# A change to a kernel

A Trainium2 kernel in raw Bass. Each change is traced through the code before it is run; then its result is given, and at the end why.

## The inputs

From the reference program:

~~~python
D_MODEL = 1024
BATCH = 1
SEQ = 1024
DEPTH = 2
DEC_BATCH = 1
DEC_SEQ = 32
PAST_LEN = 1024
CHUNK = 64
HEAD_DIM = 64
A_HEADS = 8
A_KV = 2
A_GROUP = A_HEADS // A_KV
IDX_HEADS = 4
IDX_DIM = 64
IDX_SCALE = (IDX_DIM ** -0.5) * (IDX_HEADS ** -0.5)
TOPK_MAX = 256
Q_BLOCK = 128
B_HEADS = 4
B_KV = 1
B_GROUP = B_HEADS // B_KV
WINDOW = 128
WIN_CHUNKS = WINDOW // CHUNK
M_HEADS = 4
N_MEM = 256
ROPE_THETA = 10000.0
EPS = 1e-6
A_W = A_HEADS * HEAD_DIM
B_W = B_HEADS * HEAD_DIM
M_W = M_HEADS * HEAD_DIM
MIX_W = A_W + B_W + M_W
IN_WIDTHS = (A_W, A_KV * HEAD_DIM, A_KV * HEAD_DIM, IDX_HEADS * IDX_DIM, IDX_DIM, IDX_HEADS,
             B_W, B_KV * HEAD_DIM, B_KV * HEAD_DIM, M_W, MIX_W)
IN_W = sum(IN_WIDTHS)
kernel_name = "hybrid_stream_dsa_swa_sink_mem_step"
_drawn_inputs = setup_inputs
def setup_inputs(seed: int = 0) -> dict:
    key = jax.random.key(seed)
    ks = jax.random.split(key, 18)
    f32 = jnp.float32
    nrm = lambda k, shape, scale: (jax.random.normal(k, shape, f32) * scale).astype(f32)
    return {
        "x_prompt": nrm(ks[0], (BATCH, SEQ, D_MODEL), 1.0),
        "x_sample": nrm(ks[1], (DEC_BATCH, DEC_SEQ, D_MODEL), 1.0),
        "mem_prompt": nrm(ks[2], (BATCH, N_MEM, D_MODEL), 1.0),
        "cache_a_k": nrm(ks[3], (DEPTH, DEC_BATCH, PAST_LEN, A_KV, HEAD_DIM), 1.0),
        "cache_a_v": nrm(ks[4], (DEPTH, DEC_BATCH, PAST_LEN, A_KV, HEAD_DIM), 1.0),
        "cache_idx_k": nrm(ks[5], (DEPTH, DEC_BATCH, PAST_LEN, IDX_DIM), 1.0),
        "cache_swa_k": nrm(ks[6], (DEPTH, DEC_BATCH, WINDOW, B_KV, HEAD_DIM), 1.0),
        "cache_swa_v": nrm(ks[7], (DEPTH, DEC_BATCH, WINDOW, B_KV, HEAD_DIM), 1.0),
        "cache_mem_k": nrm(ks[8], (DEPTH, DEC_BATCH, N_MEM, M_HEADS, HEAD_DIM), 1.0),
        "cache_mem_v": nrm(ks[9], (DEPTH, DEC_BATCH, N_MEM, M_HEADS, HEAD_DIM), 1.0),
        "g_norm": 1.0 + nrm(ks[10], (DEPTH, D_MODEL), 0.01),
        "w_in": nrm(ks[11], (DEPTH, D_MODEL, IN_W), D_MODEL ** -0.5),
        "sink": nrm(ks[12], (DEPTH, B_HEADS), 0.5),
        "g_mem": 1.0 + nrm(ks[13], (DEPTH, D_MODEL), 0.01),
        "w_mem_kv": nrm(ks[14], (DEPTH, D_MODEL, 2 * M_W), D_MODEL ** -0.5),
        "w_out": nrm(ks[15], (DEPTH, MIX_W, D_MODEL), MIX_W ** -0.5),
        "g_final": 1.0 + nrm(ks[16], (D_MODEL,), 0.01),
    }
def setup_inputs(seed=0):
    import zlib
    import numpy as np
    out = dict(_drawn_inputs(seed))
    spreads = {}
    factors = {'g_norm': 5.248, 'sink': 8.0, 'g_mem': 5.55, 'g_final': 5.716}
    for name, (base, spread) in spreads.items():
        noise = np.random.default_rng([zlib.crc32(name.encode()), seed]).standard_normal(out[name].shape)
        drawn = base * np.exp(spread * noise) if base else spread * noise
        out[name] = __import__('jax').numpy.asarray(drawn.astype(out[name].dtype))
    for name, factor in factors.items():
        out[name] = (out[name] * factor).astype(out[name].dtype)
    return out
~~~

## The kernel

This version passes the check below. Parts that the changes do not touch are left out, as marked.

~~~python
from contextlib import ExitStack
import concourse.bass as bass
from concourse import mybir
ALU = mybir.AluOpType
ACT = mybir.ActivationFunctionType
F32 = mybir.dt.float32
BF16 = mybir.dt.bfloat16
U32 = mybir.dt.uint32
I32 = mybir.dt.int32
AX_X = mybir.AxisListType.X
P = 128
D_MODEL = 1024
KD = D_MODEL // P
SEQ, DEC, PAST, N_MEM, DEPTH = 1024, 32, 1024, 256, 2
CHUNK, HD = 64, 64
NT = SEQ // P
SMP = NT
TILES = NT + 1
NTOK = SEQ + DEC
ROWS = [P] * NT + [DEC]
A_HEADS, A_KV, IDX_HEADS, B_HEADS, M_HEADS = 8, 2, 4, 4, 4
TOPK = min(256, SEQ // 4)
assert TOPK == min(256, (PAST + DEC) // 4)
SM_SCALE = HD ** -0.5
IDX_SCALE = HD ** -0.5 * IDX_HEADS ** -0.5
EPS = 1e-6
NEG = -3.0e38
C_AQ, C_AK, C_AV, C_IQ, C_IK, C_IW, C_BQ, C_BK, C_BV, C_MQ, C_GATE, C_END = (
    0, 512, 640, 768, 1024, 1088, 1092, 1348, 1412, 1476, 1732, 2756)
R_IQ, R_AK, R_IK, R_BQ, R_BK, R_END = 0, 256, 384, 512, 768, 896
NKEYS = [P * (t + 1) for t in range(NT)] + [PAST + DEC]
KEY_OFF = [sum(NKEYS[:t]) for t in range(TILES + 1)]
SEARCHED = [t for t in range(TILES) if NKEYS[t] > TOPK]
NS = len(SEARCHED)
SLOT = [0, 2, 1, 3]
SAMPLE_PARTS = {"KEYS": [(0, 0, 256), (0, 256, 512), (1, 0, 196), (1, 196, 452)],
                "QUERIES": [(0, 0, 256), (0, 256, 512), (1, 0, 256)]}
NORMS = TILES + N_MEM // P
# ... lines 39 to 45 left out
    t, kind, _ = item
# ... lines 47 to 70 left out
    at, early = [[] for _ in range(last[len(ITEMS) - 1] + 1)], []
    for i in range(1, len(ITEMS)):
        units, before = score_steps(i), buffer_of(i)[1]
# ... lines 74 to 80 left out
def attention_steps():
# ... lines 82 to 84 left out
        for i, _ in groups:
# ... lines 86 to 103 left out
        t, kind, kv = ITEMS[q[1]]
# ... lines 105 to 116 left out
    steps, waiting, mixes = [("EXTRA",)] + early, [], []
    for b, groups in enumerate(plan):
        steps += out[b] + masks[b] + [("ADD",) + s[1:] for s in out[b]]
        steps += scores[b]
        for i, g in groups:
            if ITEMS[i][0] == 0 and g == 0:
                steps.append(("DIVIDE", i))
            steps.append(("PT", i, g))
        steps += mixes
        mixes = []
        for s in products(plan[b - 1]) if b else []:
            (mixes if s[0] == "MIX" and s[2] else steps).append(s)
# ... lines 129 to 135 stand in the diff
        if last == "PT" != s[0]:
            order += scores
            scores = []
        if s[0] == "QK" and s[1]:
# ... lines 140 to 144 left out
def buffer_of(i):
    same = [n for n, it in enumerate(ITEMS) if (it[1] == "A") == (ITEMS[i][1] == "A")]
    at = same.index(i)
    return at % 2, same[at - 2] if at >= 2 else None
# ... lines 149 to 155 stand in the diff
        if t:
            steps.append(("KEYS_T", t - 1))
        steps += index[2:3]
        if t >= TILES - CACHE_GROUPS:
            steps.append(("CACHE", t - TILES + CACHE_GROUPS))
# ... lines 161 to 180 left out
def numbered(steps):
    score, turn, att = {}, {}, {}
# ... lines 183 to 195 left out
ITEMS = item_list()
# ... lines 197 to 208 left out
def turn_use(step, q=0):
    return TURN_USE[step + (("q", q),)]
def hybrid_stream_kernel(nc, x_prompt, x_sample, mem_prompt, cache_a_k, cache_a_v, cache_idx_k,
# ... lines 212 to 215 left out
    with ExitStack() as ctx:
        def sb(name, shape, dt=F32):
            return ctx.enter_context(nc.sbuf_tensor(name, shape, dt))
        first_sem = []
        def sem(name):
            s = ctx.enter_context(nc.semaphore(name))
            first_sem.append(s)
            return s
# ... lines 224 to 228 left out
        rope_sb = sb("rope_sb", [P, TILES, 128])
        window_mask = sb("window_mask", [P, 2 * P])
        no_mask = sb("no_mask", [P, 2 * P])
# ... lines 232 to 238 stand in the diff
        hT = sb("hT", [P, KD * NTOK])
        hT_v = hT[:, :].rearrange("p (k n) -> p k n", k=KD)
        prob_a = [hT[:, 4224 * b:4224 * (b + 1)] for b in range(2)]
        w_slot = [sb(f"w_slot{i}", [P, KD, 512]) for i in range(2)]
        query_mem = sb("query_mem", [P, 4 * NTOK])
# ... lines 244 to 257 left out
        bias = sb("bias", [P, KEY_OFF[TILES]])
# ... lines 259 to 263 left out
        x_sb = [g[:, 0:D_MODEL] for g in gate_raw]
        mem_wk = w_slot[1][:, :, 256:512]
        mem_wv = [x[:, :].rearrange("p (k n) -> p k n", k=4) for x in x_sb]
        prob_bm = [sb(f"prob_bm{b}", [P, 4 * 256]) for b in range(2)]
        work = sb("work", [P, 7744])
        relu_sb = [work[:, 1056 * b:1056 * (b + 1)] for b in range(2)]
        prob_t = [work[:, 2112 + 512 * b:2624 + 512 * b] for b in range(3)] + [sb("prob_t3", [P, 512])[:, :]]
# ... lines 271 to 276 stand in the diff
        index_relu = [prob_bm[b][:, :] for b in range(2)]
        signs = [work[:, 3648 + 528 * c:4176 + 528 * c].bitcast(BF16) for c in range(len(BY_ACT))]
        cache_k_sb = work[:, 3648:4672].rearrange("p (b n) -> p b n", b=NT)
        cache_i_sb = work[:, 4672:5696].rearrange("p (b n) -> p b n", b=NT)
        cache_w_sb = work[:, 5696:5824]
# ... lines 282 to 288 left out
        sink_arg = [sb(f"sink_arg{b}", [P, B_HEADS]) for b in range(2)]
        inv_sum = [sb(f"inv_sum{b}", [P, 32]) for b in range(2)]
        inv_turned = [[sb(f"inv_turned{b}_{bm}", [P, 32]) for bm in range(2)] for b in range(2)]
        norm_sb = sb("norm_sb", [P, KD, P])
        top = [sb(f"top{b}", [P, 8]) for b in range(4)]
        neg_top = [sb(f"neg_top{b}", [P, 4]) for b in range(4)]
        found, bit, trial, flips, kept = (sb(n, [P, NS], U32) for n in ("found", "bit", "trial", "flips", "kept"))
# ... lines 296 to 302 stand in the diff
        x_loaded = [sem(f"x_loaded{b}") for b in range(2)]
# ... lines 304 to 306 left out
        w_loaded = [sem(f"w_loaded{i}") for i in range(2)]
# ... lines 308 to 310 left out
        square_done = sem("square_done")
        mean_done = sem("mean_done")
        rstd_done = sem("rstd_done")
        x_normed = sem("x_normed")
# ... lines 315 to 351 left out
        def scores_taken(eng, step):
            u = SCORE_USE[step]
            eng.wait_ge(score_free[u % 2], u // 2 + 1)
        def turn_made(eng, step, q=0):
            eng.wait_ge(turn_full, turn_use(step, q) + 1)
        def turn_taken(eng, step, q=0):
            g = turn_use(step, q)
            eng.wait_ge(turn_free[g % 2], g // 2 + 1)
        def probs_written(eng, i, j):
            eng.wait_ge(prob_done, QK_DONE.index((i, j)) + 1)
# ... lines 362 to 375 left out
        def x_rows(t, layer=DEPTH):
            if layer == 0:
                return x_prompt[0, t * P:(t + 1) * P, :] if t < SMP else x_sample[0]
            return x_dram[t * P:t * P + ROWS[t], :]
        def x_parts(t, layer=DEPTH):
            if t < SMP:
                return [(x_sb[t % 2][:, :], x_rows(t, layer))]
            return [(x_sb[t % 2][DEC * j:DEC * (j + 1), 0:256], x_rows(t, layer)[:, 256 * j:256 * (j + 1)])
                    for j in range(4)]
        def rope_rows(ops, eng, x, w, heads, r, t, seq, before, done):
# ... lines 386 to 390 left out
            ops.tensor_tensor(w[:, :, 0:half], x[:, :, half:HD], table(HD, HD + half), ALU.mult).then_inc(seq, 1)
            ops.tensor_tensor(w[:, :, half:HD], x[:, :, 0:half], table(HD + half, 2 * HD), ALU.mult
                              ).then_inc(seq, 1)
            eng.wait_ge(seq, before + 2)
# ... lines 395 to 415 stand in the diff
                for i, t in enumerate(SEARCHED):
                    nc.gpsimd.memset(quota[:, i:i + 1], float(2 * TOPK - NKEYS[t]) if t in BY_ACT else float(TOPK))
                nc.gpsimd.memset(window_mask[:, :], 0.0).then_inc(start_made, 1)
                pool.wait_ge(start_made, 2)
                nc.gpsimd.affine_select(out=ident[:, :], in_=ident[:, :], compare_op=ALU.not_equal, fill=1.0,
                                        base=0, pattern=[[-1, P]], channel_multiplier=1).then_inc(start_made, 1)
                pool.wait_ge(start_made, 3)
                nc.gpsimd.memset(window_mask[0:CHUNK, 2 * P - CHUNK:], NEG).then_inc(start_made, 1)
# ... lines 424 to 429 stand in the diff
                def _(sp):
                    def w_cols(slot, c0, c1):
                        sp.dma_start(w_slot[slot][:, :, 0:c1 - c0],
# ... lines 433 to 457 stand in the diff
                        sp.dma_start(cache_i_sb[:, :, HD * c:HD * (c + 1)],
                                     cache_idx_k[layer, 0].rearrange("(b p) d -> p b d", p=P)
                                     ).then_inc(cache_loaded, 16)
                        sp.dma_start(cache_w_sb[:, HD * c:HD * (c + 1)],
                                     cache_swa_k[layer, 0].rearrange("p h d -> p (h d)")).then_inc(cache_loaded, 16)
                    sp.dma_start(cache_m_sb, cache_mem_k[layer, 0].rearrange(rows, p=P)).then_inc(cache_loaded, 16)
                    def kv_store(t):
# ... lines 465 to 469 left out
                        at = slice(t * P, (t + 1) * P) if t < SMP else slice(0, DEC)
                        sp.dma_start(a_k[layer, 0, at].rearrange(flat), k[0:r, R_AK:R_AK + P]).then_inc(done, 16)
                        sp.dma_start(a_v[layer, 0, at].rearrange(flat), a_v_sb[0:r, t if t < SMP else NT + 8, :]
                                     ).then_inc(done, 16)
                        sp.dma_start(i_k[layer, 0, at], k[0:r, R_IK:R_IK + HD]).then_inc(done, 16)
                        if t >= NT - 1:
                            b_k, b_v = (p_swa_k, p_swa_v) if t < SMP else (s_swa_k, s_swa_v)
                            at = slice(0, P) if t < SMP else slice(P - DEC, P)
                            sp.dma_start(b_k[layer, 0, at].rearrange(flat), k[0:r, R_BK:R_BK + HD]).then_inc(done, 16)
                            sp.dma_start(b_v[layer, 0, at].rearrange(flat),
                                         b_v_sb[0:r, t if t < SMP else NT + 1, :]).then_inc(done, 16)
# ... lines 481 to 499 left out
                    sp.dma_start(s_swa_k[layer, 0, 0:P - DEC], cache_swa_k[layer, 0, DEC:P]).then_inc(mem_stored, 16)
                    sp.dma_start(s_swa_v[layer, 0, 0:P - DEC], cache_swa_v[layer, 0, DEC:P]).then_inc(mem_stored, 16)
# ... lines 502 to 537 left out
                    def tile_load(t):
                        if t < 2:
                            for b in range(2):
                                sp.wait_ge(gate_stored[b], 16 * sum(gate_stores(f) for f in range(b, KD, 2)))
# ... lines 542 to 544 left out
                        for tile, rows in x_parts(t, layer):
                            sp.dma_start(tile, rows).then_inc(x_loaded[t % 2], 16)
# ... lines 547 to 549 left out
                    def norm_turn(t, bm):
# ... lines 551 to 558 left out
                        for u in range(2):
                            src = rows[4 * u:4 * u + 4, :].rearrange("(a k) q -> a k q", a=1)
                            sp.dma_start(norm_sb[HD * u:HD * (u + 1), 4 * bm:4 * bm + 4, 0:r],
                                         src.broadcast_to([HD, 4, r])).then_inc(norm_loaded[bm], 16)
# ... lines 563 to 570 left out
                    for t in range(1, TILES):
                        norm_turn(t, 1)
                        norm_turn(t, 0)
# ... lines 574 to 580 stand in the diff
                    sp.wait_ge(mem_stored, 16 * 6)
                @block.tensor
                def _(pe):
# ... lines 584 to 588 left out
                    def turn(step, q, blocks, pitch=P):
                        g = turn_use(step, q)
                        if g >= 2:
                            pe.wait_ge(turn_free[g % 2], g // 2)
                        flat = turn_ps[g % 2].rearrange("p k n -> p (k n)")
                        for i, src in enumerate(blocks):
                            r, c = src.shape[0], src.shape[1]
                            last = nc.tensor.transpose(flat[0:c, pitch * i:pitch * i + r], src, ident[0:r, 0:r])
                        last.then_inc(turn_full, 1)
# ... lines 598 to 604 left out
                    def project(out, cols, lhs, w, done=None):
                        for k in range(KD):
                            last = nc.tensor.matmul(out[:, 0:cols], lhs(k), w[:, k, 0:cols],
                                                    start=(k == 0), stop=(k == KD - 1))
                        return last
                    for step in STEPS:
                        kind = step[0]
# ... lines 612 to 620 stand in the diff
                                pe.wait_ge(cache_loaded, 16 * 6)
                            if c < 4:
# ... lines 623 to 629 left out
                        elif kind == "MEM":
# ... lines 631 to 634 left out
                            out, lhs = score_buffer(step), lambda k: memhT[:, k, m * P:(m + 1) * P]
# ... lines 636 to 640 left out
                        elif kind == "MEM_T":
                            m = step[1]
                            scores_taken(pe, ("MEM", m))
                            turn(step, 0, [mem_k_sb[m][:, P * j:P * (j + 1)] for j in range(2)])
                        elif kind in ("KEYS", "QUERIES"):
                            t = step[1]
# ... lines 647 to 663 stand in the diff
                            f = step[1]
                            if f == 0:
# ... lines 666 to 672 stand in the diff
                            for c, o in enumerate(gate_banks(f)):
                                for k in range(KD):
                                    last = nc.tensor.matmul(o, w[:, k, :], hT_v[:, k, THIRD * c:THIRD * (c + 1)],
                                                            start=(k == 0), stop=(k == KD - 1))
# ... lines 677 to 803 left out
                def _(act):
# ... lines 805 to 813 left out
                    for step in scalar_order(STEPS):
                        kind = step[0]
                        if kind == "COUNT":
                            counted += 1
                            act.wait_ge(trial_ready, counted)
                            for c, t in enumerate(BY_ACT):
                                r, i = ROWS[t], SEARCHED.index(t)
                                ins = nc.scalar.activation(signs[c][0:r, 0:NKEYS[t]], bias[0:r, KEY_OFF[t]:KEY_OFF[t + 1]],
                                                           ACT.Sign, bias=neg_trial[0:r, i:i + 1],
                                                           accum_out=count[0:r, i:i + 1])
                            ins.then_inc(act_counted, 1)
# ... lines 825 to 833 stand in the diff
                            c = step[1]
                            bank, free = turned(step)
                            if c < 4:
                                dst = akT if c < 2 else ikT
                                dst = dst[:, SEQ + 512 * (c % 2):SEQ + 512 * (c % 2 + 1)].rearrange("p (g n) -> p g n", g=4)
# ... lines 839 to 841 left out
                            else:
                                ins = nc.scalar.copy(bkT[:, SEQ:SEQ + P], bank[:, 0, :])
                            ins.then_inc(free, 1)
                        elif kind == "MEM":
# ... lines 846 to 852 stand in the diff
                        elif kind == "MEM_T":
# ... lines 854 to 859 stand in the diff
                            ps, free = scores(step)
# ... lines 861 to 863 left out
                            second = 512 - C_IK
                            def put(dst, c0, c1):
                                if t == SMP:
                                    slot, at = (0, c0 - C_AK) if c1 <= C_IK else (1, c0 - C_IK)
# ... lines 868 to 870 left out
                                c0, c1 = (c0 - C_AK, c1 - C_AK) if c1 <= C_IK else (c0 + second, c1 + second)
# ... lines 872 to 933 left out
                        elif kind == "QK":
# ... lines 935 to 940 left out
                            act.wait_ge(neg_top_done, QK_DONE.index((i, j)) + 1)
                            if what == "A":
                                pair = j // chunks_of(i)
                                for u in range(A_KV):
                                    head, neg = 2 * u + pair, neg_b[0:r, 2 * pair + u:2 * pair + u + 1]
                                    p, col = prob[0:r, 1056 * head:1056 * head + NKEYS[t]], sum_cols(i, head)
                                    ins = nc.scalar.activation(p, p, ACT.Exp, bias=neg, scale=SM_SCALE,
                                                               accum_out=sums[t % 2][0:r, col:col + 1])
# ... lines 949 to 953 left out
                            for slot in range(4):
                                at, col = slice(256 * slot, 256 * slot + w), sum_cols(i, slot)
                                ins = nc.scalar.activation(prob[0:r, at], prob[0:r, at],
                                                           ACT.Exp, bias=neg_b[0:r, slot:slot + 1], scale=SM_SCALE,
                                                           accum_out=sums[t % 2][0:r, col:col + 1])
# ... lines 959 to 967 left out
                @block.gpsimd
                def _(pool):
                    for step in STEPS:
                        kind = step[0]
# ... lines 972 to 990 stand in the diff
                            pool.wait_ge(gate_loaded[t % 2], 16 * (t // 2 + 1))
                            pool.wait_ge(norm_loaded[bm], 32 * t)
                            nc.gpsimd.tensor_tensor(gate_sb[t % 2][:, k, 0:r], gate_sb[t % 2][:, k, 0:r],
                                                    norm_sb[:, k, 0:r], ALU.mult).then_inc(gate_scaled[bm], 1)
                @block.vector
                def _(dve):
# ... lines 997 to 1062 left out
                    def search_step(i, before, base, per_step):
# ... lines 1064 to 1072 left out
                        for c, t in enumerate(SEARCHED):
                            if t not in BY_ACT:
                                linked(nc.vector.tensor_scalar(tie_a[0:ROWS[t], 0:NKEYS[t]], scored(c),
                                                               value[0:ROWS[t], c:c + 1], None, ALU.is_ge, ALU.add,
                                                               accum_out=count[0:ROWS[t], c:c + 1]))
# ... lines 1078 to 1085 left out
                    for step in STEPS:
                        kind = step[0]
# ... lines 1088 to 1101 stand in the diff
                                       memhT[:, 4 * q:4 * q + 4, (n - TILES) * P:(n - TILES + 1) * P])
                                g = gamma[:, int(n >= TILES), 4 * q:4 * q + 4].rearrange("p (k a) -> p k a", a=1)
                                nc.vector.tensor_tensor(dst, bank[:, :, 0:r], g.broadcast_to([P, 4, r]), ALU.mult
                                                        ).then_inc(free, 1)
# ... lines 1106 to 1111 stand in the diff
                            rope_rows(nc.vector, dve, x, w, R_END // HD, r, t, dve_seq, order.n, rope_done)
                            order.n += 3
                            w, w_abs, w_neg, w_sign = (a[0:r, t, :] for a in (iw, iw_abs, iw_neg, iw_sign))
                            link(nc.vector.tensor_scalar(w_neg, w, -IDX_SCALE, None, ALU.mult))
# ... lines 1116 to 1144 left out
                        elif kind == "TOPK":
                            for b in range(2):
                                dve.wait_ge(kv_stored[b], 16 * kv_dmas(b, TILES))
                            for t in range(TILES):
                                if t not in SEARCHED:
                                    s = bias[:, KEY_OFF[t]:KEY_OFF[t + 1]]
# ... lines 1151 to 1156 stand in the diff
                            i, j = step[1:]
                            t, what, g = ITEMS[i]
                            r = ROWS[t]
                            prob, top_b, neg_b = item_buffers(i)
                            ps, free = scores(step)
                            if j == 0 and buffer_of(i)[1] is not None:
                                probs_turned(dve, buffer_of(i)[1])
                            if what == "A":
                                pair, c = j // chunks_of(i), j % chunks_of(i)
                                n, k0, at, top_at = NKEYS[t], KEY_OFF[t], 512 * c, 2 * pair
                                w = min(512, n - at)
# ... lines 1168 to 1177 left out
                                if n > 1024:
                                    at, c = 1024, 0
# ... lines 1180 to 1187 left out
                                nc.vector.tensor_scalar(neg_b[0:r, top_at:top_at + 2],
                                                        top_b[0:r, 4 * c + top_at:4 * c + top_at + 2], -SM_SCALE, None,
                                                        ALU.mult).then_inc(neg_top_done, 1)
# ... lines 1191 to 1194 left out
                            for slot in range(4):
                                at = slice(256 * slot, 256 * slot + w)
                                ins = nc.vector.tensor_tensor_reduce(
                                    prob[0:r, at], ps[0:r, at], mask, 1.0, -3.4e38, ALU.add, ALU.max,
                                    top_b[0:r, slot:slot + 1])
# ... lines 1200 to 1209 stand in the diff
                                                        ).then_inc(neg_top_done, 1)
                        elif kind == "EXTRA":
                            ps, free = scores(step)
                            signal(nc.vector.tensor_copy(extra_sb[:, :, :], ps[0:DEC, :].rearrange(
                                "p (g n) -> p g n", g=2)[:, :, 0:4 * DEC]), free, SCORE_USE[step] // 2 + 1)
                        elif kind == "SCALE":
# ... lines 1216 to 1225 left out
                            at = slice(8 * bm, 8 * bm + 8)
                            link(nc.vector.reciprocal(inv_sum[b][0:r, at], sums[b][0:r, at]))
                            signal(nc.vector.transpose(inv_turned[b][bm][0:r, :], inv_sum[b][0:r, :]), inv_made[bm], t)
                        elif kind == "DIVIDE":
                            i = step[1]
                            t, what, _ = ITEMS[i]
# ... lines 1232 to 1234 left out
                            if what == "B":
                                for u in range(2):
                                    at = slice(cols[2 * u], cols[2 * u] + 2)
# ... lines 1238 to 1240 left out
                            for u in range(2):
                                at = slice(cols[2 * u], cols[2 * u] + 2)
                                ins = nc.vector.reciprocal(inv_sum[t][0:r, at], sums[t][0:r, at])
                            link(ins)
                            for slot in range(4):
                                at = (1056 if what == "A" else 256) * slot
# ... lines 1247 to 1258 left out
                        elif kind == "MIX":
# ... lines 1260 to 1262 left out
                            dve.wait_ge(pv_done, ATT_GROUP[(i, len(groups_of(ITEMS[i])) - 1)] + 1)
# ... lines 1264 to 1272 left out
                            nc.vector.tensor_tensor(mixed_t[b][:, k, 0:r], (out_bm_ps if bm else out_a_ps)[:, :, 0:r],
                                                    gate_sb[b][:, k, 0:r], ALU.mult
                                                    ).then_inc(mixed_bm if bm else mixed_a, 1)
                        elif kind == "ADD":
# ... lines 1277 to 1283 stand in the diff
                                                        ALU.add).then_inc(free, 1)
                                continue
                            nc.vector.tensor_tensor(x_sb[t % 2][0:r, cols], ps[0:r, 0:512], x_sb[t % 2][0:r, cols],
                                                    ALU.add).then_inc(free, 1)
# ... lines 1288 to 1294 left out
        with nc.Block() as block:
            @block.sync
            def _(sp):
                sp.dma_start(g_final_sb, g_final.rearrange("(a n) -> a n", a=1).broadcast_to([P, D_MODEL])
                             ).then_inc(params_loaded, 16)
                for t in range(TILES):
                    sp.dma_start(last_x[t][0:ROWS[t], :], x_rows(t)).then_inc(last_loaded[t], 16)
                for t in range(TILES):
                    sp.wait_ge(x_added, t + 1)
                    dst = y_prompt[0, t * P:(t + 1) * P, :] if t < SMP else y_sample[0]
                    sp.dma_start(dst, last_x[t][0:ROWS[t], :]).then_inc(x_stored[t % 2], 16)
                for b in range(2):
                    sp.wait_ge(x_stored[b], 16 * len(range(b, TILES, 2)))
            @block.scalar
            def _(act):
                for t in range(TILES):
                    r = ROWS[t]
                    act.wait_ge(last_loaded[t], 16)
                    if t:
                        act.wait_ge(square_done, t)
                    nc.scalar.activation(square_out[0:r, :], last_x[t][0:r, :], ACT.Square,
                                         accum_out=sumsq[0:r, t:t + 1]).then_inc(square_done, 1)
            @block.gpsimd
            def _(pool):
                for t in range(TILES):
                    r = ROWS[t]
                    pool.wait_ge(square_done, t + 1)
                    nc.gpsimd.tensor_scalar(meansq[0:r, t:t + 1], sumsq[0:r, t:t + 1], 1.0 / D_MODEL, EPS,
                                            ALU.mult, ALU.add).then_inc(mean_done, 1)
                    pool.wait_ge(mean_done, t + 1)
                    nc.gpsimd.tensor_tensor(rstd[0:r, t:t + 1], meansq[0:r, t:t + 1], half_neg[0:r, 0:1],
                                            ALU.pow).then_inc(rstd_done, 1)
            @block.vector
            def _(dve):
                dve.wait_ge(params_loaded, 16)
                for t in range(TILES):
                    r = ROWS[t]
                    dve.wait_ge(rstd_done, t + 1)
                    nc.vector.scalar_tensor_tensor(out=last_x[t][0:r, :], in0=last_x[t][0:r, :],
                                                   scalar=rstd[0:r, t:t + 1], in1=g_final_sb[0:r, :],
                                                   op0=ALU.mult, op1=ALU.mult).then_inc(x_added, 1)
# ... lines 1336 to 1371 left out
~~~

## The check

Each version is built for the chip and then run in the instruction-level simulator with its race detector on. The run must end, and the outputs must be finite and agree with the reference within bounds. A version can fail by a data race, a semaphore race, a deadlock, NaN or inf, wrong values, a read of memory that it has not written, or a refusal by the build. The simulator fills memory that was never written with NaN and refuses most reads of bytes that still belong to an earlier tile.

## Change 1, to the kernel above

~~~diff
--- before.py
+++ after.py
@@ -129,7 +129,7 @@
         steps += waiting
         waiting = [d for q in scores[b] for d in divisors(q)]
     steps += mixes + waiting + products(plan[-1])
-    return steps + [s for t, c in ((NT - 1, 1), (SMP, 0)) for s in (("OUT", t, c), ("ADD", t, c))]
+    return steps + [("HEAD", 0), ("HEAD", 1)] + [s for t, c in ((NT - 1, 1), (SMP, 0)) for s in (("OUT", t, c), ("ADD", t, c))]
 def scalar_order(steps):
     order, scores, last = [], [], None
     for s in steps:
@@ -149,7 +149,7 @@
 def index_steps(t):
     return [("INDEX", t, hp, c) for hp in range(IDX_HEADS // 2) for c in range(-(-NKEYS[t] // 512))]
 def plan():
-    steps = [("SQUARE", 0), ("SQUARE", 1), ("NORM", 0), ("NORM", 1)]
+    steps = [("NORM", 0), ("NORM", 1)]
     for t in range(TILES):
         index = index_steps(t - 2) if t - 2 in SEARCHED else []
         steps += [("SQUARE", t + 2), ("KEYS", t)] + index[0:1] + [("NORM", t + 2)] + index[1:2]
@@ -232,7 +232,7 @@
         half_neg = sb("half_neg", [P, 16])
         one = sb("one", [P, 1])
         gamma = sb("gamma", [P, 2, KD])
-        sink_sb = sb("sink_sb", [P, B_HEADS])
+        sinks = [sb(f"sink_sb{b}", [P, B_HEADS]) for b in range(DEPTH)]
         sumsq = sb("sumsq", [P, 16])
         meansq = sb("meansq", [P, 16])
         rstd = sb("rstd", [P, 16])
@@ -271,6 +271,9 @@
         gate_sb = [work[:, 3648 + 1024 * b:4672 + 1024 * b].rearrange("p (k n) -> p k n", k=KD) for b in range(2)]
         mixed_t = [work[:, 5696 + 1024 * b:6720 + 1024 * b].rearrange("p (k n) -> p k n", k=KD) for b in range(2)]
         raw = [work[:, R_END * b:R_END * (b + 1)] for b in range(2)]
+        head_x = [work[:, D_MODEL * n:D_MODEL * (n + 1)] for n in range(2)]
+        head_w = bias[:, 0:KD * 512].rearrange("p (k n) -> p k n", k=KD)
+        head_square = bias[:, KD * 512:KD * 512 + 512].bitcast(BF16)
         raw_turned = work[:, 2112:2112 + R_END]
         query_raw = [work[:, 2112 + 768 * b:2880 + 768 * b] for b in range(2)]
         query_turned = work[:, 5696:6208]
@@ -296,7 +299,15 @@
         count, quota, margin, least, need = (sb(n, [P, NS]) for n in ("count", "quota", "margin", "least", "need"))
         neg_trial = sb("neg_trial", [P, NS])
         start_made = sem("start_made")
+        scales_made = sem("scales_made")
         rope_loaded = sem("rope_loaded")
+        head_params = [sem(f"head_params{b}") for b in range(DEPTH)]
+        head_loaded = [[sem(f"head_loaded{b}_{n}") for n in range(2)] for b in range(DEPTH)]
+        head_w_loaded = [[sem(f"head_w_loaded{b}_{i}") for i in range(2)] for b in range(DEPTH)]
+        head_squared = sem("head_squared")
+        head_mean = sem("head_mean")
+        head_rstd = sem("head_rstd")
+        head_normed = sem("head_normed")
         last_loaded = [sem(f"last_loaded{t}") for t in range(TILES)]
         first_sem.clear()
         params_loaded = sem("params_loaded")
@@ -395,21 +406,63 @@
             ops.tensor_tensor(x, x, table(0, HD), ALU.mult).then_inc(seq, 1)
             eng.wait_ge(seq, before + 3)
             ops.tensor_tensor(x, x, w, ALU.add).then_inc(done, 1)
+        def head_loads(sp, layer):
+            for n in range(2):
+                sp.dma_start(head_x[n], x_rows(n, layer)).then_inc(head_loaded[layer][n], 16)
+        def gamma_loads(sp, layer):
+            with nc.allow_non_contiguous_dma("per-feature scales, one per partition"):
+                for i, scales in enumerate((g_norm, g_mem)):
+                    sp.dma_start(gamma[:, i, :], scales[layer].rearrange("(k p) -> p k", p=P)
+                                 ).then_inc(head_params[layer], 16)
+        def sink_loads(sp, layer):
+            for h in range(B_HEADS):
+                sp.dma_start(sinks[layer][:, SLOT[h]:SLOT[h] + 1],
+                             sink[layer, h:h + 1].rearrange("(a n) -> a n", a=1).broadcast_to([P, 1])
+                             ).then_inc(head_params[layer], 16)
+        def head_cols(sp, layer, i, dst):
+            c0, c1 = ((C_AK, C_IK), (C_IK, C_MQ))[i]
+            sp.dma_start(dst[:, :, 0:c1 - c0], w_in[layer, :, c0:c1].rearrange("(k p) n -> p k n", p=P)
+                         ).then_inc(head_w_loaded[layer][i], 16)
+        def head_squares(act, layer, n):
+            act.wait_ge(head_loaded[layer][n], 16)
+            if 2 * layer + n:
+                act.wait_ge(head_squared, 2 * layer + n)
+            nc.scalar.activation(head_square, head_x[n], ACT.Square, accum_out=sumsq[:, n:n + 1]
+                                 ).then_inc(head_squared, 1)
+        def head_rstds(pool, layer, n):
+            at = 2 * layer + n + 1
+            pool.wait_ge(head_squared, at)
+            nc.gpsimd.tensor_scalar(meansq[:, n:n + 1], sumsq[:, n:n + 1], 1.0 / D_MODEL, EPS, ALU.mult, ALU.add
+                                    ).then_inc(head_mean, 1)
+            pool.wait_ge(head_mean, at)
+            nc.gpsimd.tensor_tensor(rstd[:, n:n + 1], meansq[:, n:n + 1], half_neg[:, 0:1], ALU.pow
+                                    ).then_inc(head_rstd, 1)
+        def head_scales(dve, layer, n):
+            dve.wait_ge(head_rstd, 2 * layer + n + 1)
+            nc.vector.tensor_scalar(head_x[n], head_x[n], rstd[:, n:n + 1], None, ALU.mult).then_inc(head_normed, 1)
         with nc.Block() as block:
             @block.sync
             def _(sp):
-                sp.dma_start(rope_sb[:, 0:NT, :], rope_table[0:SEQ, :].rearrange("(t p) c -> p t c", p=P)
-                             ).then_inc(rope_loaded, 16)
-                sp.dma_start(rope_sb[0:DEC, SMP, :], rope_table[SEQ:NTOK, :]).then_inc(rope_loaded, 16)
-                sp.wait_ge(rope_loaded, 32)
+                head_loads(sp, 0)
+                gamma_loads(sp, 0)
+                head_cols(sp, 0, 0, w_slot[0])
+            @block.scalar
+            def _(act):
+                act.wait_ge(scales_made, 1)
+                for n in range(2):
+                    head_squares(act, 0, n)
+            @block.vector
+            def _(dve):
+                for n in range(2):
+                    head_scales(dve, 0, n)
             @block.gpsimd
             def _(pool):
+                nc.gpsimd.memset(sumsq[:, :], 1.0).then_inc(scales_made, 1)
+                nc.gpsimd.memset(half_neg[:, :], -0.5).then_inc(scales_made, 1)
                 nc.gpsimd.memset(ident[:, :], 0.0).then_inc(start_made, 1)
-                nc.gpsimd.memset(half_neg[:, :], -0.5)
                 nc.gpsimd.memset(no_mask[:, :], 0.0)
                 nc.gpsimd.memset(one[:, :], 1.0)
                 nc.gpsimd.memset(iw[:, :, :], 0.0)
-                nc.gpsimd.memset(sumsq[:, :], 1.0)
                 nc.gpsimd.memset(count[:, :], 0.0)
                 for b in range(2):
                     nc.gpsimd.memset(inv_sum[b][:, :], 0.0)
@@ -424,6 +477,9 @@
                 pool.wait_ge(start_made, 4)
                 nc.gpsimd.memset(window_mask[CHUNK:P, 0:CHUNK], NEG).then_inc(start_made, 1)
                 pool.wait_ge(start_made, 5)
+                pool.wait_ge(scales_made, 2)
+                for n in range(2):
+                    head_rstds(pool, 0, n)
         for layer in range(DEPTH):
             with nc.Block() as block:
                 @block.sync
@@ -433,25 +489,20 @@
                                      w_in[layer, :, c0:c1].rearrange("(k p) n -> p k n", p=P)
                                      ).then_inc(w_loaded[slot], 16)
                     def x_load(n):
-                        if n >= 2:
+                        if n >= 4:
                             turn_made(sp, ("NORM", n - 2), 1)
                         src = x_rows(n, layer) if n < TILES else mem_prompt[0, (n - TILES) * P:(n - TILES + 1) * P, :]
                         sp.dma_start(x_sb[n % 2][0:norm_rows(n), :], src).then_inc(x_loaded[n % 2], 16)
-                    with nc.allow_non_contiguous_dma("per-feature scales, one per partition"):
-                        sp.dma_start(gamma[:, 0, :], g_norm[layer].rearrange("(k p) -> p k", p=P)
-                                     ).then_inc(params_loaded, 16)
-                        sp.dma_start(gamma[:, 1, :], g_mem[layer].rearrange("(k p) -> p k", p=P)
-                                     ).then_inc(params_loaded, 16)
-                    x_load(0)
-                    x_load(1)
-                    for h in range(B_HEADS):
-                        sp.dma_start(sink_sb[:, SLOT[h]:SLOT[h] + 1],
-                                     sink[layer, h:h + 1].rearrange("(a n) -> a n", a=1).broadcast_to([P, 1])
-                                     ).then_inc(params_loaded, 16)
-                    w_cols(0, C_AK, C_IK)
-                    w_cols(1, C_IK, C_MQ)
                     x_load(2)
                     x_load(3)
+                    if layer == 0:
+                        head_cols(sp, 0, 1, w_slot[1])
+                        sp.dma_start(rope_sb[:, 0:NT, :], rope_table[0:SEQ, :].rearrange("(t p) c -> p t c", p=P)
+                                     ).then_inc(rope_loaded, 16)
+                        sp.dma_start(rope_sb[0:DEC, SMP, :], rope_table[SEQ:NTOK, :]).then_inc(rope_loaded, 16)
+                        sink_loads(sp, 0)
+                    else:
+                        w_cols(0, C_AK, C_IK)
                     rows = "(b p) h d -> p b (h d)"
                     sp.dma_start(cache_k_sb, cache_a_k[layer, 0].rearrange(rows, p=P)).then_inc(cache_loaded, 16)
                     for c in range(2):
@@ -574,7 +625,16 @@
                         x_store(t - 1)
                         if t + 1 < TILES:
                             tile_load(t + 1)
+                        if t == NT - 1 and layer + 1 < DEPTH:
+                            scores_taken(sp, ("QK", ITEMS.index((SMP, "A", 0)), 0))
+                            head_loads(sp, layer + 1)
+                            turn_taken(sp, ("NORM", NORMS - 1), 1)
+                            gamma_loads(sp, layer + 1)
+                            sink_loads(sp, layer + 1)
+                            head_cols(sp, layer + 1, 0, head_w)
                     x_store(SMP)
+                    if layer + 1 < DEPTH:
+                        head_cols(sp, layer + 1, 1, w_slot[1])
                     for b in range(2):
                         sp.wait_ge(x_stored[b], 16 * sum(len(x_parts(t)) for t in range(b, TILES, 2)))
                         sp.wait_ge(kv_stored[b], 16 * kv_dmas(b, TILES))
@@ -612,9 +672,13 @@
                         if kind == "NORM":
                             n = step[1]
                             r = norm_rows(n)
-                            pe.wait_ge(x_normed, n + 1)
+                            if n >= 2:
+                                pe.wait_ge(x_normed, n - 1)
+                            else:
+                                pe.wait_ge(head_normed, 2 * layer + n + 1)
+                            x = x_sb[n % 2] if n >= 2 else head_x[n]
                             for q in range(2):
-                                turn(step, q, [x_sb[n % 2][0:r, P * k:P * (k + 1)] for k in range(4 * q, 4 * q + 4)])
+                                turn(step, q, [x[0:r, P * k:P * (k + 1)] for k in range(4 * q, 4 * q + 4)])
                         elif kind == "CACHE":
                             c = step[1]
                             if c == 0:
@@ -647,17 +711,22 @@
                             r, stage = ROWS[t], ("KEYS", "QUERIES").index(kind)
                             for q in range(2):
                                 turn_taken(pe, ("NORM", t), q)
-                            pe.wait_ge(w_loaded[0], 16 * (stage + 1))
+                            w0 = head_w if layer and kind == "KEYS" and t < 4 else w_slot[0]
+                            if stage or w0 is w_slot[0] and layer:
+                                pe.wait_ge(w_loaded[0], 16 * (stage + min(layer, 1)))
+                            else:
+                                pe.wait_ge(head_w_loaded[layer][0], 16)
+                            w1_loaded = (w_loaded[1], 16 * stage) if stage else (head_w_loaded[layer][1], 16)
                             out = score_buffer(step)
                             lhs = lambda k: hT_v[:, k, t * P:t * P + r]
                             if t == SMP:
-                                pe.wait_ge(w_loaded[1], 16 * (stage + 1))
+                                pe.wait_ge(*w1_loaded)
                                 project_sample(out, lhs, [lambda k, s=s, c0=c0, c1=c1: w_slot[s][:, k, c0:c1]
                                                           for s, c0, c1 in SAMPLE_PARTS[kind]]
                                                ).then_inc(score_full, 1)
                                 continue
-                            project(out[0:r, 0:512], 512, lhs, w_slot[0])
-                            pe.wait_ge(w_loaded[1], 16 * (stage + 1))
+                            project(out[0:r, 0:512], 512, lhs, w0)
+                            pe.wait_ge(*w1_loaded)
                             cols = (C_MQ - C_IK, C_GATE - C_MQ)[stage]
                             project(out[0:r, 512:1024], cols, lhs, w_slot[1]).then_inc(score_full, 1)
                         elif kind == "GATE":
@@ -666,7 +735,7 @@
                                 pe.wait_ge(gate_w0_loaded, 16)
                             else:
                                 for b in range(1 if f < 4 else 2):
-                                    pe.wait_ge(w_loaded[b], 16 * 3)
+                                    pe.wait_ge(w_loaded[b], 16 * (3 if layer and b == 0 else 2))
                             score_buffer(step)
                             at = P * (f % 4)
                             w = w_slot[f // 4][:, :, at:at + P] if f else gate_w0
@@ -825,9 +894,9 @@
                         elif kind == "SQUARE":
                             n = step[1]
                             r = norm_rows(n)
-                            act.wait_ge(x_loaded[n % 2], 16 * (n // 2 + 1))
-                            if n:
-                                act.wait_ge(square_done, n)
+                            act.wait_ge(x_loaded[n % 2], 16 * (n // 2))
+                            if n > 2:
+                                act.wait_ge(square_done, n - 2)
                             nc.scalar.activation(square_out[0:r, :], x_sb[n % 2][0:r, :], ACT.Square,
                                                  accum_out=sumsq[0:r, n:n + 1]).then_inc(square_done, 1)
                         elif kind == "CACHE":
@@ -846,7 +915,7 @@
                             m = step[1]
                             ps, free = scores(step)
                             if m == 0:
-                                act.wait_ge(square_done, NORMS)
+                                act.wait_ge(square_done, NORMS - 2)
                             nc.scalar.copy(mem_k_sb[m], ps[:, 0:256])
                             ins = nc.scalar.copy(mv_sb[:, 0, m, :], ps[:, 256:512])
                             ins.then_inc(free, 1)
@@ -854,6 +923,8 @@
                             m = step[1]
                             bank, free = turned(step)
                             nc.scalar.copy(mkT[:, 0, :, m * P:(m + 1) * P], bank[:, 0:2, :]).then_inc(free, 1)
+                        elif kind == "HEAD" and layer + 1 < DEPTH:
+                            head_squares(act, layer + 1, step[1])
                         elif kind == "KEYS":
                             t = step[1]
                             r, b = ROWS[t], t % 2
@@ -972,19 +1043,23 @@
                         if kind == "SQUARE":
                             n = step[1]
                             r = norm_rows(n)
-                            pool.wait_ge(square_done, n + 1)
+                            pool.wait_ge(square_done, n - 1)
                             nc.gpsimd.tensor_scalar(meansq[0:r, n:n + 1], sumsq[0:r, n:n + 1], 1.0 / D_MODEL, EPS,
                                                     ALU.mult, ALU.add).then_inc(mean_done, 1)
-                            pool.wait_ge(mean_done, n + 1)
+                            pool.wait_ge(mean_done, n - 1)
                             nc.gpsimd.tensor_tensor(rstd[0:r, n:n + 1], meansq[0:r, n:n + 1], half_neg[0:r, 0:1],
                                                     ALU.pow).then_inc(rstd_done, 1)
                         elif kind == "QUERIES":
                             t = step[1]
                             r = ROWS[t]
+                            if layer == 0 and t == 0:
+                                pool.wait_ge(rope_loaded, 32)
                             scores_taken(pool, ("QUERIES", t))
                             q = query_raw[t % 2][0:r, 0:512].rearrange("p (h d) -> p h d", d=HD)
                             w = query_turned[0:r, :].rearrange("p (h d) -> p h d", d=HD)
                             rope_rows(nc.gpsimd, pool, q, w, A_HEADS, r, t, pool_seq, 3 * t, query_roped)
+                        elif kind == "HEAD" and layer + 1 < DEPTH:
+                            head_rstds(pool, layer + 1, step[1])
                         elif kind == "GATE_SCALE":
                             t, bm = step[1:]
                             r, k = ROWS[t], slice(4 * bm, 4 * bm + 4)
@@ -1088,14 +1163,14 @@
                         if kind == "SQUARE":
                             n = step[1]
                             r = norm_rows(n)
-                            dve.wait_ge(rstd_done, n + 1)
+                            dve.wait_ge(rstd_done, n - 1)
                             nc.vector.tensor_scalar(x_sb[n % 2][0:r, :], x_sb[n % 2][0:r, :], rstd[0:r, n:n + 1], None,
                                                     ALU.mult).then_inc(x_normed, 1)
                         elif kind == "NORM":
                             n = step[1]
                             r = norm_rows(n)
                             if n == 0:
-                                dve.wait_ge(params_loaded, 16 * (2 + B_HEADS))
+                                dve.wait_ge(head_params[layer], 16 * (2 if layer == 0 else 2 + B_HEADS))
                             for q in range(2):
                                 bank, free = turned(step, q)
                                 dst = (hT_v[:, 4 * q:4 * q + 4, n * P:n * P + r] if n < TILES else
@@ -1106,6 +1181,8 @@
                         elif kind == "ROPE":
                             t = step[1]
                             r = ROWS[t]
+                            if layer == 0 and t == 0:
+                                dve.wait_ge(rope_loaded, 32)
                             scores_taken(dve, ("KEYS", t))
                             x = raw[t % 2][0:r, :].rearrange("p (h d) -> p h d", d=HD)
                             w = raw_turned[0:r, :].rearrange("p (h d) -> p h d", d=HD)
@@ -1151,6 +1228,8 @@
                                     link(nc.vector.memset(s, 0.0))
                                     link(nc.vector.memset(s[0:CHUNK, NKEYS[t] - CHUNK:], NEG))
                             top_k()
+                        elif kind == "HEAD" and layer + 1 < DEPTH:
+                            head_scales(dve, layer + 1, step[1])
                         elif kind == "MASK":
                             mask_part(*step[1:])
                         elif kind == "QK":
@@ -1200,10 +1279,10 @@
                             signal(ins, free, SCORE_USE[step] // 2 + 1)
                             if what == "B":
                                 link(nc.vector.scalar_tensor_tensor(out=top_b[0:r, 0:4], in0=top_b[0:r, 0:4],
-                                                                    scalar=SM_SCALE, in1=sink_sb[0:r, :],
+                                                                    scalar=SM_SCALE, in1=sinks[layer][0:r, :],
                                                                     op0=ALU.mult, op1=ALU.max))
                                 link(nc.vector.tensor_scalar(neg_b[0:r, :], top_b[0:r, 0:4], -1.0, None, ALU.mult))
-                                nc.vector.tensor_tensor(sink_arg[t % 2][0:r, :], sink_sb[0:r, :], neg_b[0:r, :], ALU.add
+                                nc.vector.tensor_tensor(sink_arg[t % 2][0:r, :], sinks[layer][0:r, :], neg_b[0:r, :], ALU.add
                                                         ).then_inc(neg_top_done, 1)
                             else:
                                 nc.vector.tensor_scalar(neg_b[0:r, :], top_b[0:r, 0:4], -SM_SCALE, None, ALU.mult
@@ -1277,7 +1356,7 @@
                             t, c = step[1:]
                             r, cols = ROWS[t], slice(512 * c, 512 * (c + 1))
                             ps, free = scores(("OUT", t, c))
-                            loads = len(range(t % 2, NORMS, 2)) + t // 2 + len(x_parts(t))
+                            loads = len(range(t % 2, NORMS, 2)) - 1 + t // 2 + len(x_parts(t))
                             dve.wait_ge(x_loaded[t % 2], 16 * loads)
                             if t == SMP:
                                 nc.vector.tensor_tensor(x_sb[t % 2][:, 0:256], ps[:, 0:256], x_sb[t % 2][:, 0:256],
~~~

### Trace

1. Hunks in order.
- `attention_steps` appends `("HEAD", 0)`, `("HEAD", 1)` before the last OUT/ADD pairs. `plan` drops `SQUARE` 0 and 1.
- `sink_sb` becomes `sinks[0..1]`. `head_x` aliases `work[0:2048]`, `head_w` aliases `bias[0:4096]`, and `head_square` aliases `bias[4096:4608]` as bf16.
- New semaphores are made before `first_sem.clear()`. New helpers load, square and scale tiles 0 and 1.
- The first block now loads x, gamma and the first weights. Its rope loads and `sp.wait_ge(rope_loaded, 32)` go.
- The layer start loads x 2 and 3, the second weights, rope and sinks.
- The layer end prefetches for layer 1.
- PE waits, gate waits, SQUARE counts and the ADD count are shifted. `rope_loaded` waits move to QUERIES 0 and ROPE 0.
- The NORM wait becomes `head_params[layer]`. Two sink reads are renamed.

2. SQUARE counts. For n=2, ACT waits `x_loaded[0]` at 16*(2//2)=16, the first load in that slot. For n=3 it waits `x_loaded[1]` at 16, and for n=10 `x_loaded[0]` at 80, the fifth of loads 2, 4, 6, 8, 10. Pool waits `square_done` n-1: 1 at n=2, 9 at n=10. `mean_done`, `rstd_done` and `x_normed` use the same n-1. The plan still issues SQUARE 2 to 10 for t=0..8. MEM's `NORMS - 2` is 9, all nine squares. All agree.

3. ADD count. For t=0: 6-1+0+1=6, meaning five norm loads and one residual load. For t=1: 5-1+0+1=5. For t=8: 6-1+4+4=13, meaning five norm loads, tiles 0, 2, 4, 6, and four parts. These hold.

4. Weight counts. In layer 0, KEYS waits `head_w_loaded[0][0]` and `[0][1]` at 16, one DMA each. QUERIES waits `w_loaded[0]` at 16*(1+0)=16, its first `w_cols`. GATE waits 32. In layer 1, KEYS 0..3 read `head_w`, KEYS 4..8 wait `w_loaded[0]` at 16, QUERIES 32, GATE 48. Slot 1 has 16 and 32 in both layers. The printed loads match; the hidden later `w_cols` calls are unchanged.

5. Does `head_w` outlive its bytes? `NKEYS` is 128, 256, ..., 1024, 1056, so `KEY_OFF[8]`=4608. `head_w` plus `head_square` ends at exactly 4608 and the sample's bias is untouched. `head_square` is 512 fp32 words, 1024 bf16 values, which fits the square of a 1024-wide row. In layer 1 the first INDEX step is for tile 2 and stands at t=4, after KEYS 4, so its matmuls follow KEYS 3 on PE. The Trainium skill's TensorE page has matmuls complete in program order, and INDEX results depend on those matmuls, so a bias overwrite cannot precede the last `head_w` read. In layer 0, SP waits `scores_taken(sp, ("QK", ITEMS.index((SMP, "A", 0)), 0))` before the prefetch. Item order and mask code are left out, so whether every earlier bias and `work` reader is behind that is not settled by print.

6. Head chain. Pool's `memset(sumsq)` increments `scales_made` first, and ACT waits 1 before writing column 0. ACT's square n waits `head_squared` at 2*layer+n, serialising the `head_square` writes. Pool waits 1, 2, then 3, 4 in layer 1. `half_neg` is covered by `scales_made` 2. DVE waits `head_rstd` 1..4, PE `head_normed` 1..4. These semaphores precede `first_sem.clear()`, so cumulative values fit. HEAD on DVE scales `head_x` in place only after Pool, which follows ACT's read. This chain is closed.

7. x_dram reads by `head_loads(sp, 1)`. They need stores of tiles 0 and 1 landed. `tile_load(2)` and `tile_load(3)` reuse those slots earlier in the loop; their waits are in lines 542-544, left out.

8. Rope. Both loads are on `rope_loaded`, total 32, and both consumers wait 32. Later uses on Pool and DVE follow those waits in queue order. The removed wait is replaced.

9. Now `head_params[0]`. In the first block `gamma_loads(sp, 0)` issues two DMAs of 16, total 32. Nothing in that block waits for them: SP's body ends after `head_cols(sp, 0, 0, w_slot[0])`, and ACT, Pool and DVE wait on other semaphores. Then layer 0's SP runs `x_load(2)`, `x_load(3)` (no wait, since `n >= 4` is false), `head_cols`, two rope DMAs, and `sink_loads(sp, 0)`: four DMAs of 16 on the same `head_params[0]`. Its final total is 96.

DVE at NORM 0 runs `dve.wait_ge(head_params[layer], 16 * (2 if layer == 0 else 2 + B_HEADS))`, that is 32. Can anything but the gamma DMAs bring the count to 32? SP issues the sinks without waiting for DVE to pass NORM 0's wait, so all six may be in flight together. Gamma is a strided per-feature load; a sink DMA is a small one. The Trainium skill's DMA page says nothing gives FIFO completion per issuing engine, and that two in-flight DMAs sharing one semaphore let a wait pass on the later one's increments. So 16 from one gamma and 16 from a sink can satisfy 32 while `gamma[:, 1, :]` or even `gamma[:, 0, :]` is pending.

Could the block boundary order it? A printed block end shows no wait on these DMAs, and the layer-end prefetch likewise crosses the boundary on its own semaphores. Every other prefetch got a separate semaphore (`head_loaded[b][n]`, `head_w_loaded[b][i]`); here two groups share one and the first group is waited for by count. This is not ordered.

10. Who waits for the sinks in layer 0? `head_params` is a new name, so no unchanged hidden line can use it; its only wait is NORM's 32. DVE's QK for "B" reads `in1=sinks[layer][0:r, :]` with nothing awaiting 96. The DMA write to `sinks[0]` has no wait of its own before that read, which comes much later, in attention. Layer 1 waits 96 and is complete; its gamma prefetch follows `turn_taken(sp, ("NORM", NORMS - 1), 1)`, the last gamma reader.

11. Operands. `tensor_scalar` with a [P,1] scalar, and Square into a bf16 SBUF view with fp32 accumulation, break no stated rule. Space grows by one [128,4] tile. HEAD's guard `layer + 1 < DEPTH` keeps layer 1 from waiting on loads never issued, so no deadlock appears.

12. Weighing: two points concern the same layer 0 parameters. The wait for 32 on a semaphore that receives 96 from six unordered DMAs stands at the first NORM. The sink read without a wait of its own comes only in attention. The forecast is a semaphore race at NORM 0, with a data race on `sinks[0]` as the next likeliest report. A pass would require completion of SP's DMAs to be taken as in order, which the DMA page denies.

Verdict before the run: it fails with a semaphore race (chance of passing: 12 in 100).

### Result

The version failed with a semaphore race.

~~~text
SemaphoreRace: SP (I-131) increments semaphore 103:head_params0 from 32 to 48 and is not ordered after DVE (I-4250)'s wait for it >= 32, which can be met by SP (I-54) (incremented it to 16), SP (I-55) (incremented it to 32) and also by SP (I-55) (incremented it to 32) and this update: on hardware the wait may pass after either.
~~~

## Trying a fix

Step 9 found this: `head_params0` counts gamma's DMAs (I-54, I-55) to 32, and I-131, a sink load, makes 48 without being ordered after DVE's wait I-4250. Sink loads need their own semaphore, awaited at 64 before DVE reads `sinks`, which also closes step 10.

~~~diff
--- before.py
+++ after.py
@@ -303,4 +303,5 @@
         rope_loaded = sem("rope_loaded")
         head_params = [sem(f"head_params{b}") for b in range(DEPTH)]
+        sink_params = [sem(f"sink_params{b}") for b in range(DEPTH)]
         head_loaded = [[sem(f"head_loaded{b}_{n}") for n in range(2)] for b in range(DEPTH)]
         head_w_loaded = [[sem(f"head_w_loaded{b}_{i}") for i in range(2)] for b in range(DEPTH)]
@@ -419,5 +420,5 @@
                 sp.dma_start(sinks[layer][:, SLOT[h]:SLOT[h] + 1],
                              sink[layer, h:h + 1].rearrange("(a n) -> a n", a=1).broadcast_to([P, 1])
-                             ).then_inc(head_params[layer], 16)
+                             ).then_inc(sink_params[layer], 16)
         def head_cols(sp, layer, i, dst):
             c0, c1 = ((C_AK, C_IK), (C_IK, C_MQ))[i]
@@ -1171,5 +1172,5 @@
                             r = norm_rows(n)
                             if n == 0:
-                                dve.wait_ge(head_params[layer], 16 * (2 if layer == 0 else 2 + B_HEADS))
+                                dve.wait_ge(head_params[layer], 16 * 2)
                             for q in range(2):
                                 bank, free = turned(step, q)
@@ -1279,4 +1280,5 @@
                             signal(ins, free, SCORE_USE[step] // 2 + 1)
                             if what == "B":
+                                dve.wait_ge(sink_params[layer], 16 * B_HEADS)
                                 link(nc.vector.scalar_tensor_tensor(out=top_b[0:r, 0:4], in0=top_b[0:r, 0:4],
                                                                     scalar=SM_SCALE, in1=sinks[layer][0:r, :],
~~~

`head_params[layer]` now ends at 32 and `sink_params[layer]` at 64, so each wait needs all its DMAs. The loads never wait for the QK step that awaits them, so no deadlock is expected. Two semaphores are added before `first_sem.clear()`, hence stay cumulative. The main risk is a second race that the first hid, in the layer 1 prefetch into `work`, `bias` or `w_slot[1]`, whose earlier readers are partly left out. Chance of passing: 69 in 100.

The patched version passed the check.

The run confirms that gamma's wait for 32 and the sinks' wait for 64 are accepted; the patched version was not run on a chip. The patch cures the fault. It keeps the early gamma load and gives up only a shared semaphore in each layer. The wait before the `sinks` read was not tried without the other hunks. The risk named for left-out readers of `work`, `bias` and `w_slot[1]` did not show.

## Why change 1 failed

The deciding rule is that an increment which a wait does not count may meet that wait when it is ordered neither after the wait nor after the increments that the wait counts. With it goes the DMA page of the Trainium skill: DMAs that share a semaphore need not complete in order. Before the change, the printed wait asked for all six loads, `16 * (2 + B_HEADS)`, which covered the sinks too. The wait could pass on a chip before all of `gamma` has landed, since that page reports stale data from such sharing; this kernel was not run on one.

The trace in hindsight. The forecast was right. Step 9 decided it, and the result settles its doubt whether the block boundary keeps the wait safe: the checker still finds the wait ambiguous. Step 10's second point, layer 0's sinks with no wait of their own in print, was not reported as a separate race; the patched version adds a wait for 64 on `sink_params[layer]` before the read. Steps 5 and 7 left item order and the waits in `tile_load` to left-out lines; the patched version keeps those prefetch lines, and the checker accepts them.

To carry over. When a wait counts only some of a semaphore's increments, check that each of the others is ordered after that wait or after the increments that it counts. Where neither holds, a semaphore of its own for each group is one cure. Data that the uncounted group brings needs a wait that covers it before it is read.
